# A change to a kernel

A Trainium2 kernel in raw Bass. Each change is traced through the code before it is run; then its result is given, and at the end why.

## The inputs

From the reference program:

~~~python
D_MODEL = 1024
BATCH = 1
SEQ = 256
DEPTH = 2
HEAD_DIM = 64
NSA_HEADS = 8
NSA_GROUPS = 2
NSA_HPG = NSA_HEADS // NSA_GROUPS
CMP_LEN = 32
CMP_STRIDE = 16
CMP_HIDDEN = 256
SEL_BLK = 64
N_SEL = 16
WINDOW = 512
DSA_HEADS = 8
DSA_KV_RANK = 128
IDX_HEADS = 8
IDX_DIM = 64
DSA_TOPK = 256
DIFF_HEADS = 8
DIFF_DIM = 64
D_FF = 4 * D_MODEL
NUM_BUCKETS = 32
MAX_DISTANCE = 128
REL_HEADS = NSA_HEADS + DSA_HEADS
QBLK = 128
N_EVEN = (DEPTH + 1) // 2
N_ODD = DEPTH // 2
ALPHA = (2 * DEPTH) ** 0.25
BETA = (8 * DEPTH) ** -0.25
NEG_INF = -1e30
BIG = 1e9
EPS = 1e-5
NSA_Q = NSA_HEADS * HEAD_DIM
NSA_KV = 2 * NSA_GROUPS * HEAD_DIM
NSA_GATE = NSA_HEADS * 3
DSA_Q = DSA_HEADS * HEAD_DIM
EVEN_SIZES = (NSA_Q, NSA_KV, NSA_KV, NSA_KV, NSA_GATE, DSA_Q, DSA_KV_RANK, IDX_HEADS * IDX_DIM, IDX_DIM, IDX_HEADS)
EVEN_IN = sum(EVEN_SIZES)
EVEN_OUT = NSA_Q + DSA_HEADS * HEAD_DIM
ODD_IN = 3 * DIFF_HEADS * 2 * DIFF_DIM
ODD_OUT = DIFF_HEADS * 2 * DIFF_DIM
DEPTH_2 = 1
CONV_W = 5
def setup_inputs(seed=0):
    out = dict(first_inputs(seed))
    for name, value in second_inputs(seed + 1).items():
        if name != "x":
            out[name + "_2"] = value
    return out
def setup_inputs(seed=0):
    import zlib
    import numpy as np
    out = dict(_drawn_inputs(seed))
    spreads = {}
    factors = {'nsa_pe_k': 19.988,
     'dsa_kv_norm': 8.0,
     'diff_subln': 8.0,
     'dn_out_norm_2': 11.687,
     'q_norm_2': 27.356,
     'k_norm_2': 27.284,
     'norm_mix_post_2': 3.6,
     'norm_mlp_pre_2': 13.642,
     'norm_mlp_post_2': 51.804}
    for name, (base, spread) in spreads.items():
        noise = np.random.default_rng([zlib.crc32(name.encode()), seed]).standard_normal(out[name].shape)
        drawn = base * np.exp(spread * noise) if base else spread * noise
        out[name] = __import__('jax').numpy.asarray(drawn.astype(out[name].dtype))
    for name, factor in factors.items():
        out[name] = (out[name] * factor).astype(out[name].dtype)
    return out
~~~

## The kernel

This version passes the check below. Parts that the changes do not touch are left out, as marked.

~~~python
import math
from contextlib import ExitStack
from functools import partial
import numpy as np
import concourse.bass as bass
from concourse import mybir
F32 = mybir.dt.float32
F32R = mybir.dt.float32r
ALU = mybir.AluOpType
ACT = mybir.ActivationFunctionType
AX_X = mybir.AxisListType.X
ROOTS = "natural_log_exp_and_others"
P = 128
D = 1024
KT = D // P
SEQ = 256
QT = SEQ // P
DFF = 4 * D
# ... lines 19 to 27 left out
CMP_LEN, CMP_STRIDE = 32, 16
# ... lines 29 to 31 left out
HALF = 64
# ... lines 33 to 37 left out
KW = SLOT // D
N_UP = DFF // CW
LAG = 2
US = 4
LEVELS = 7
JOIN = LEVELS - 1
# ... lines 44 to 57 left out
    at = np.where(dist >= 0, t5_bucket(dist), NUM_BUCKETS)
    return np.ascontiguousarray(rows[at].transpose(0, 2, 1))
def square_masks():
# ... lines 61 to 63 left out
    j = i // HALF * HALF + np.arange(HALF)[None, :]
    for back in (0, 1):
        for level in range(JOIN):
# ... lines 67 to 82 left out
for _name, _n in COLUMNS:
    COL_AT[_name] = (sum(n for _, n in COLUMNS[:len(COL_AT)]), _n)
N_COLS = sum(n for _, n in COLUMNS)
# ... lines 86 to 88 left out
        np.eye(P, dtype=np.float32), turn(inputs["c"]), turn(inputs["ada_b"]), turn(inputs["ln_g"]),
# ... lines 90 to 92 left out
class Signal:
    def __init__(self, nc, ctx, engine):
        self.nc, self.ctx, self.engine = nc, ctx, engine
# ... lines 96 to 98 left out
        self.counts, self.on = {}, None
    def stage(self, name):
        if name not in self.sems:
            self.sems[name] = self.ctx.enter_context(self.nc.semaphore(f"{self.engine}_{name}"))
        self.on = name
# ... lines 104 to 127 left out
    def at(self, name, times=1):
# ... lines 129 to 136 left out
    def take(self, e, name, signal, *told, hold=False):
        i = self.free.pop(0)
        if self.emptied[i] is not None:
            of, what = self.emptied[i]
            e.wait_ge(*of.at(*what))
        self.emptied[i] = (signal, told)
        self.by_name[name] = i
        if not hold:
            self.free.append(i)
        return self.t[i]
# ... lines 147 to 158 left out
        self.at, self.top = 0, 0
    def take(self, name, *shape, rows=P, dtype=F32, at=None):
        n = int(np.prod(shape))
        if at is None:
            at, self.at = self.at, self.at + -(-n // 8) * 8
        assert self.base + 4 * (at + n) <= self.end, (name, at, n, (self.end - self.base) // 4)
        self.top = max(self.top, at + n)
        t = self.nc.alloc_sbuf_tensor_at(name, [P, n], dtype, offset=self.base + 4 * at)
        a = t[0:rows, :]
        if len(shape) == 2:
            return a.rearrange("p (a b) -> p a b", a=shape[0])
        if len(shape) == 3:
            return a.rearrange("p (a b c) -> p a b c", a=shape[0], b=shape[1])
        return a
# ... lines 173 to 187 left out
WEIGHTS = [
# ... lines 189 to 191 left out
    *[c_ for i in range(4) for c_ in cols_of("od_w_in", 0, i * CW, D + i * CW, 2 * D + i * CW)],
# ... lines 193 to 200 left out
WIDTH = {"nsa_w2_k": HALF, "nsa_w2_v": HALF, "nsa_w1_k": 256, "nsa_w1_v": 256}
def piece_shape(piece):
    name, _, kind, *at_n = piece
    return (P, KT, sum(at_n[1::2])) if kind == "cols" else (P, at_n[1], WIDTH.get(name, D))
def raw_name(key):
    return "raw_" + (key if isinstance(key, str) else "_".join(str(k) for k in key))
# ... lines 207 to 213 left out
        at, n = at_n
        w = w[:, at * n:at * n + n, :]
    return np.ascontiguousarray(w).reshape(P, -1)
def program(nc, I, out):
    ctx = ExitStack()
    with ctx:
        mem = Memory(nc)
# ... lines 221 to 240 left out
        x_tok = mem.take("x_tok", QT, D)
# ... lines 242 to 257 left out
        n_tok = mem.take("n_tok", QT, D)
        y_tmp = mem.take("y_tmp", QT, D)
# ... lines 260 to 262 left out
        ln_rows = mem.take("ln_rows", 2, D)
        gate_rows = mem.take("gate_rows", 2, D)
# ... lines 265 to 289 left out
        v_cmp = mem.take("v_cmp", 2, HALF)
# ... lines 291 to 304 left out
        w2 = mem.take("w2", 2, 2, HALF, at=spare_at + 3568)
        ik_tok = mem.take("ik_tok", QT, HALF, at=spare_at + 3824)
# ... lines 307 to 315 left out
        late_at = phase_base + 160
        LATE = 9
        all_masks = mem.take("masks", 6 * P + (2 * JOIN + 1) * HALF, at=late_at)
        masks = all_masks[:, 0:6 * P].rearrange("p (a b) -> p a b", a=6)
        half_masks = all_masks[:, 6 * P:].rearrange("p (a b) -> p a b", a=2 * JOIN + 1)
        after = late_at + (6 + 2 * LEVELS) * P
        a_log_row, dtb_row = mem.take("a_log_row", 8, at=after), mem.take("dtb_row", 8, at=after + 8)
        qk_norm_row = mem.take("qk_norm_row", 2, 64, at=after + 16)
        rope = mem.take("rope", 3, 64, at=after + 144)
        meta_x = mem.take("meta_x", D, rows=META, at=after + 336)
# ... lines 326 to 328 left out
        IN2 = MLP1 + 2 * N_UP
        OUT2 = IN2 + 11
        MLP2 = OUT2 + 4
        assert len(WEIGHTS) == MLP2 + 2 * N_UP
        PLACE, BEFORE = [], []
        for c in range(len(WEIGHTS)):
            may = range(2 if c < MLP0 or IN2 + 9 <= c < MLP2 else 3)
# ... lines 336 to 348 left out
        LOADS = [
# ... lines 350 to 353 left out
            *mlp_loads(MLP0, {2 + 2 * i: a for i, a in enumerate(
# ... lines 355 to 357 left out
            *w(IN2, IN2 + 1, IN2 + 2), *raw_("ba"), *w(*range(IN2 + 3, OUT2 + 4)), *w(*range(MLP2, MLP2 + 2 * N_UP))]
# ... lines 359 to 361 left out
        BY_SELF = {("ada", 0, 4 + i // 2, i % 2): (name, LAND_OF[:i].count(name) + 1) for i, name in enumerate(LAND_OF)}
        LAND_BEFORE = {item: [o for o in BY_SELF if BY_SELF[o] == (name, nth - 1)] for item, (name, nth) in BY_SELF.items()}
        LOAD_AT = {item: k for k, item in enumerate(LOADS)}
        RING = [item for item in LOADS if item not in BY_SELF]
        RING_AT = {item: k for k, item in enumerate(RING)}
# ... lines 367 to 390 left out
        def low_made(c):
            return vec.at("low", c)
        def ring_free(item):
            if item[0] == "w":
                return low_made(item[1])
# ... lines 396 to 450 left out
        def keep_running(e, n, *name):
            if n:
                b = ps.take(e, ("idle", *name), pe, "idle", *name)
                for _ in range(n):
                    m = e.matmul(b[:, 0:P], ident, ident, start=True, stop=True)
                m.then_inc(*pe.up("idle", *name))
        def idle_products(e, b, n):
            for _ in range(n):
# ... lines 459 to 461 left out
        ADA_N = {a: n for n, a in enumerate(ADA_ORDER)}
# ... lines 463 to 533 left out
        HALVES = (slice(0, HALF), slice(HALF, P))
        PARTS = ((0, slice(0, P)), (1, slice(P, UC)))
        def project(e, c, dst, n=2):
            e.wait_ge(*low_made(c))
# ... lines 538 to 562 left out
        def ev_tensor(e):
# ... lines 564 to 566 left out
            for n, j in enumerate((0, 2, 1, 3)):
# ... lines 568 to 577 left out
            for i in range(2):
# ... lines 579 to 581 left out
                for t in range(QT):
                    for k in range(4 * i, 4 * i + 4):
                        m = e.matmul(ps.of(("kv", t))[:, 0:P + 8 + HALF], hT[:, k, tok(t)], w_[:, k, :], start=k == 0, stop=k == KT - 1)
# ... lines 585 to 596 left out
            for t in range(QT):
                m = e.transpose(b[0:HALF, tok(t)], ik_tok[:, t, :], ident)
# ... lines 599 to 633 left out
            for i in range(2):
                m = e.matmul(b[0:HALF, 0:30], w2[:, 0, i, :], gel[:, 0, i, :], start=i == 0, stop=i == 1)
# ... lines 636 to 672 left out
        def ev_scalar(e):
# ... lines 674 to 676 left out
            for i, (js, mine) in enumerate((((0, 2), range(0, 4)), ((1, 3), range(4, 6)))):
# ... lines 678 to 680 left out
                e.wait_ge(*landed.at("xT", i + 1))
# ... lines 682 to 700 left out
            for t in range(QT):
                e.activation(ik_tok[:, t, :], ps.of(("kv", t))[:, P + 8:P + 8 + HALF], ACT.Copy).then_inc(
                    *(act.up("ik_tok") if t else act.up()))
            for i in range(2):
                e.wait_ge(*pe.at("product", "raw", i))
                for g in range(2):
                    s_ = ps.of(("raw", i))[HALVES[g], :]
                    e.activation(raw[0:HALF, 2 * i + g, :], s_[:, 0:SEQ], ACT.Copy).then_inc(*act.up())
                    c = e.activation(raw[HALF:P, 2 * i + g, 0:SEQ - 1], s_[:, 1:SEQ], ACT.Copy)
# ... lines 710 to 715 left out
            e.activation(ikT[0:HALF, :], ps.of("ik")[0:HALF, 0:SEQ], ACT.Copy).then_inc(*act.up())
            e.activation(ikT[HALF:P, :], ps.of("ik")[0:HALF, 0:SEQ], ACT.Copy).then_inc(*act.up("ik"))
# ... lines 718 to 750 left out
            for half in range(2):
                c = e.activation(kcT[HALVES[half], :, :], ps.of("kc")[0:HALF, 0:30].rearrange("p (g n) -> p g n", g=2),
# ... lines 753 to 755 left out
            for base in range(0, P, 32):
                c = e.activation(v_cmp[base:base + NCMP, :, :],
                                 ps.of("vc")[0:NCMP, 0:2 * HALF].rearrange("p (g n) -> p g n", g=2), ACT.Copy)
# ... lines 759 to 774 left out
        def ev_vector(e):
# ... lines 776 to 791 left out
            for i in range(2):
# ... lines 793 to 797 left out
                if i:
                    e.wait_ge(*vec.at("mod", 0, i))
                    e.wait_ge(*landed.at("xT", 2))
# ... lines 801 to 892 left out
        def ev_gpsimd(e):
# ... lines 894 to 911 left out
            first = (2 * P - 1 - (P + CMP_LEN - 1)) // CMP_STRIDE + 1
            e.wait_ge(*pool.at("bc_blank"))
            e.wait_ge(*landed.at("bias", 2))
            e.tensor_copy(bc[:, 0:8, 0:first], bias[:, 0:8, P + CMP_LEN - 1::CMP_STRIDE]).then_inc(*pool.up())
# ... lines 916 to 978 left out
        def out_multiply(e, tag, c, src, t, first, last):
            w_ = weights(c)
            for kk, (h_, l_) in enumerate(src):
                for half in range(2):
                    cs = half_cols(half)
                    m = split_mm(e, ps.of((tag, t, half))[:, :], (h_[:, tok(t)], l_[:, tok(t)]),
                                 (w_[0][:, kk, cs], w_[1][:, kk, cs]), first and kk == 0, last and kk == KW - 1)
            return m
        def out_step(e, tag, c, src, first):
            e.wait_ge(*low_made(c))
            for t in range(QT):
                m = out_multiply(e, tag, c, src, t, first, False)
            m.then_inc(*pe.up("used", c))
        def out_half(e, tag, c, src, t, half, last):
            w_, cs = weights(c), half_cols(half)
            for kk, (h_, l_) in enumerate(src):
# ... lines 995 to 997 left out
        def out_tail(e, tag, cs, srcs, second=None, whole=True):
            e.wait_ge(*low_made(cs[0]))
            if whole:
                out_multiply(e, tag, cs[0], srcs[0], 0, False, False)
            for t in range(QT):
                for half, name in enumerate(("out_half", "out")):
# ... lines 1004 to 1007 left out
                    if t == 0 and half == 0:
                        e.wait_ge(*low_made(cs[1]))
# ... lines 1010 to 1028 left out
        def two_values_tensor(e, d):
            h, branch = NSA[2 * d]
            g, c0, i = h // 4, BRANCH[branch][1], h // 2
            v_ = lambda t: v_sw[:, t, c0 + g * HALF:c0 + (g + 1) * HALF]
# ... lines 1033 to 1050 left out
        def attention_tensor(e):
            for d in range(8):
# ... lines 1053 to 1059 left out
                elif d < 3:
                    if d == 1:
                        e.wait_ge(*low_made(7))
# ... lines 1063 to 1090 left out
            for step in range(2, 8 + 4):
# ... lines 1092 to 1111 left out
                if h >= 0:
# ... lines 1113 to 1118 left out
                    e.matmul(ps.of(pair)[HALVES[h % 2], 0:SEQ], w_uv[:, h * HALF:(h + 1) * HALF], olat[:, h % 2, :],
# ... lines 1120 to 1185 left out
        def attention_vector(e):
# ... lines 1187 to 1242 left out
            for h in range(2):
# ... lines 1244 to 1246 left out
                for _ in range(2):
# ... lines 1248 to 1250 left out
            for step in range(2, 8 + 4):
# ... lines 1252 to 1258 left out
                if step < 8:
                    for _ in range(2):
# ... lines 1261 to 1308 left out
        def feature_high(e, by, tag, t, i, dst, halves_, at, rows=P):
# ... lines 1310 to 1312 left out
        def feature_low(e, tag, t, i, dst, halves_, at, rows=P):
# ... lines 1314 to 1329 left out
        def norm_scalar(e, tag, c0):
            g, b = mod_cols[:, 0, :], mod_cols[:, 1, :]
            for t in range(QT):
# ... lines 1333 to 1339 left out
                e.activation(n_tok[:, t, 512:D], y_tmp[:, t, 512:D], ACT.Identity, scale=rstd, bias=shift).then_inc(
# ... lines 1341 to 1418 left out
        def mlp_tensor(e, tag, base, between, behind, beside={}):
            u_of = lambda i: [(uH[:, i % US * KW + k, :], uL[:, i % US * KW + k, :]) for k in range(KW)]
            for step in range(N_UP + LAG):
                if step < N_UP:
                    c = up_at(base, step)
                    b = ps.take(e, ("up", tag, step), act, "relu", tag, step)
                    e.wait_ge(*low_made(c))
# ... lines 1426 to 1498 left out
        def pair_product(e, i, part):
            c = OD + 3 * i + part
            b = ps.take(e, ("pair", i, part), act, "pair", i, part)
            e.wait_ge(*low_made(c))
# ... lines 1503 to 1510 left out
        def diff_tensor(e):
# ... lines 1512 to 1522 left out
            for step in range(STEPS):
# ... lines 1524 to 1558 left out
                if step == 9:
                    e.wait_ge(*low_made(OD_OUT + 1))
# ... lines 1561 to 1685 left out
            lower_weights(e, OD_OUT + 3)
            pair_norm(3)
            for i in (2, 3):
                pair_low(i)
            lower_weights(e, MLP1)
        TT_ROWS = (P, P, META)
        TOK_AT = (META, META + P, 0)
        mem.at = after_cols
        cT = mem.take("cT", 12, L2)
        av = mem.take("av", 3, P)
        ba = mem.take("ba", 3, 16)
        st2 = mem.take("st2", 3, 24)
        ex_row = mem.take("ex_row", 8)
        assert mem.at <= after_cols + 2 * QT * D
        two_at = mem.at = after_cols + 2 * QT * D
        u2T = mem.take("u2T", KT, L2)
        meta_n = mem.take("meta_n", D, rows=META)
        assert mem.at <= ln_at
        conv = mem.take("conv", 12, L2 + 4)
        kv_tok = mem.take("kv_tok", 3, 2, 512)
        z_tok = mem.take("z_tok", QT, 512)
        aqk_at = mem.at
        aqk = mem.take("aqk", 3, 10, 64)
        assert mem.at <= late_at, (mem.at, late_at)
        BUFS = ("a", "qk", "aT", "qk_last", "x", "xT", "w", "bv", "bek", "kdec", "qdec", "s")
        mem.at = two_at
        d1_at = [split_at[i // 4] + i % 4 * 512 for i in range(8)] + [split_at[i // 2] + KT * L2 + i % 2 * 512 for i in range(4)]
        first_bufs = [{n: mem.take(f"d0_{n}", 4, P) for n in BUFS},
                      {n: mem.take(f"d1_{n}", 4, P, at=d1_at[i]) for i, n in enumerate(BUFS)}]
# ... lines 1715 to 1722 stand in the diff
                         for i, n in enumerate(("a", "aT", "w"))},
                      "x": mem.take(f"d{d}_x_meta", 8, META, at=early_at[d] + 3 * 512 + 3 * 64),
                      "kdec": mem.take(f"d{d}_kdec_meta", 4, P, at=after + 336 + d * 512),
                      "bv": last_bufs[d]["bv"], "bek": last_bufs[d]["bek"]} for d in range(2)]
        buf = {(d, t): (meta_bufs if t == 2 else first_bufs if t == d else last_bufs)[d] for d in range(2) for t in range(3)}
        state = [first_bufs[d]["s"] for d in range(2)]
        mem.at = phase_base + 4640
        aT = mem.take("aT", 4, SEQ)
        akT = mem.take("akT", 2, L2)
        rot_at = mem.at
        rot = mem.take("rot", 10, 64)
        sqk = mem.take("sqk", 10, 64)
        rst = mem.take("rst", 3, 10)
        q_scale = mem.take("q_scale", QT, 8)
        o_acc = mem.take("o_acc", QT, 512)
        dst_ = {(d, t): mem.take(f"d{d}{t}_st", 6, 4) for d in range(2) for t in range(3)}
        assert mem.at <= phase_base + 4640 + 2 * SLOT
        za = [mem.take(f"za{i}", 2, L2, at=aqk_at + i * 2 * L2) for i in range(2)]
        paT = [mem.take(f"paT{i}", 2, UC, at=(rot_at, aqk_at + 4 * L2)[i]) for i in range(2)]
        ast = [mem.take(f"ast{i}", 2, 4, at=rot_at + 2 * UC + 8 * i) for i in range(2)]
        assert 4 * L2 + 2 * UC <= 3 * 10 * 64 and 2 * UC + 16 <= 2 * 10 * 64
        mem.at = after_cols
        n_end = mem.take("n_end", QT, D)
        h_end = mem.take("h_end", KT, SEQ)
        post_mlp = mem.take("post_mlp", D)
        st3 = mem.take("st3", QT, 16)
        relu_end = mem.take("relu_end", 2, 512)
        post_mix = mem.take("post_mix", D, at=after + 336)
        post = (post_mix, post_mlp)
        wH, wL = halves(0, KT, L2)
# ... lines 1753 to 1759 left out
        def meta_norm_scalar(e):
# ... lines 1761 to 1763 left out
            rsqrt(e, rms[0:META, 1, 2:3], rms[0:META, 0, 2:3], 1.0 / D, eps6)
# ... lines 1765 to 1776 left out
        def two_norms_scalar(e):
            for t in range(QT):
# ... lines 1779 to 1785 left out
                e.activation(stats[:, t, 20:21], sums[:, 0:1], ACT.Identity, bias=eps6, scale=1.0 / D).then_inc(*act.up())
                e.wait_ge(*vec.at("x", "m1", t, 1))
                e.activation(n_tok[:, t, 512:D], x_tok[:, t, 512:D], ACT.Square, accum_out=sums[:, 1:2]).then_inc(*act.up())
                e.wait_ge(*act.now())
                rsqrt(e, rms[:, 1, t:t + 1], sums[:, 1:2], 1.0 / D, stats[:, t, 20:21], "rms", t)
# ... lines 1791 to 1801 left out
            round_weights(e, IN2 + 1)
        def two_norms_vector(e):
# ... lines 1804 to 1818 left out
            def second_norm(t):
                e.wait_ge(*act.at("rms", t))
                e.tensor_scalar(n_tok[:, t, 512:D], x_tok[:, t, 512:D], rms[:, 1, t:t + 1], None, ALU.mult).then_inc(
# ... lines 1822 to 1835 left out
            lower_weights(e, IN2 + 1)
        def conv_product(e, c, i0):
            e.wait_ge(*low_made(c))
            for i in range(2):
                b = ps.take(e, ("conv", i0 + i), act, "conv", i0 + i)
                if c == IN2 and i == 0:
# ... lines 1842 to 1846 left out
        def rows_product(e, c, name):
            e.wait_ge(*low_made(c))
# ... lines 1849 to 1872 left out
        def in_tensor(e, axial, ahead):
# ... lines 1874 to 1880 left out
            for n, i0 in enumerate((4, 6, 0, 2, 8, 10)):
                conv_product(e, IN2 + n, i0)
# ... lines 1883 to 1891 left out
            e.wait_ge(*low_made(IN2 + 6))
            for t in range(3):
                b = ps.take(e, ("akv", t), act, "akv", t)
                m = token_product3(e, weights(IN2 + 6), CW, w_split, slice(TOK_AT[t], TOK_AT[t] + P), b[:, 0:CW])
                m.then_inc(*pe.up("akv", t))
            pe.also("used", IN2 + 6)
            norm_sums(e, 1)
            norm_sums(e, 0)
            rows_product(e, IN2 + 7, "aq0")
            steps_of(ahead, 1)
            rows_product(e, IN2 + 8, "aq1")
            steps_of(ahead, 2)
            rows_product(e, IN2 + 9, "z0")
            rows_tensor(e, 0)
            steps_of(ahead, 1)
            rows_product(e, IN2 + 10, "z1")
# ... lines 1908 to 1916 left out
        def in_scalar(e, axial, ahead):
# ... lines 1918 to 1926 left out
            conv_copies(IN2, 4)
            conv_copies(IN2 + 1, 6)
            silu(1)
            conv_copies(IN2 + 2, 0)
            conv_copies(IN2 + 3, 2)
            silu(0)
            conv_copies(IN2 + 4, 8)
            conv_copies(IN2 + 5, 10)
            round_weights(e, IN2 + 8)
# ... lines 1936 to 1951 left out
            for half in range(2):
                round_weights(e, IN2 + 9 + half)
# ... lines 1954 to 1962 left out
            for half in range(2):
# ... lines 1964 to 1966 left out
                if half == 0:
                    rows_scalar(e, 0)
                    steps_of(ahead, 1)
                    round_weights(e, OUT2)
# ... lines 1971 to 1973 left out
        def in_vector(e, axial, ahead):
# ... lines 1975 to 1987 left out
            lower_weights(e, IN2 + 2)
            lower_weights(e, IN2 + 3)
            taps(1)
            lower_weights(e, IN2 + 4)
            lower_weights(e, IN2 + 5)
# ... lines 1993 to 2000 left out
            for c in range(IN2 + 6, IN2 + 9):
# ... lines 2002 to 2028 left out
            lower_weights(e, IN2 + 9)
            steps_of(ahead, 2)
            lower_weights(e, IN2 + 10)
# ... lines 2032 to 2035 left out
            lower_weights(e, OUT2)
# ... lines 2037 to 2056 left out
        def steps_of(axial, n):
            for _ in range(n):
# ... lines 2059 to 2065 left out
            return b[0:C, :].rearrange("p (h c) -> p h c", h=4)[:, :, 0:C if n is None else n]
        def per_head(c):
            return c.unsqueeze(2).broadcast_to([c.shape[0], 4, P])
        def by_half(b, rows, n, at=0, groups=4):
            return b[rows, at:at + groups * HALF].rearrange("p (g c) -> p g c", g=groups)[:, :, 0:n]
        def halves_of(k, B, C, real, back):
            if not real:
                return (slice(0, C),), None, None, B["x"][0:C], B["w"][0:C, :, 0:C]
            x = B["x"].rearrange("p a b -> p (a b)").rearrange("p (g c) -> p g c", g=8)
            w = B["w"].rearrange("p a b -> p (a b)")[:, 0:4 * HALF].rearrange("p (g c) -> p g c", g=4)
            return HALVES, HALVES[back], HALVES[1 - back], x, w
        def turns(real, l):
            return real and l < JOIN - 1
        before = {(0, 0): (0, 2), (0, 1): (0, 0), (1, 1): (1, 2), (1, 0): (1, 1)}
        def delta_tensor(e, d, t, first):
            C, back, cols_, real, v_ = of_chunk(d, t)
            k = (d, t)
            B, S = buf[k], state[d]
            n_levels = LEVELS if real else 4
            M1 = masks[0:C, back, 0:C]
            parts, near, far, xs, ws = halves_of(k, B, C, real, back)
            N = HALF if real else C
            at = lambda h: slice(h * HALF, h * HALF + N)
            g = ba[0:C, t, 8 + 4 * d:12 + 4 * d]
            four = lambda b: [b[0:C, h * P:h * P + C] for h in range(4)]
            b = ps.take(e, ("gc", k), act, "e_tot_in", k)
            e.wait_ge(*vec.at("bg"))
            if t == 2:
                e.wait_ge(*landed.at("late", LATE))
# ... lines 2095 to 2101 stand in the diff
            n = P if real else C
            b = ps.take(e, ("R", k), act, "a", k)
            e.wait_ge(*act.at("w", k))
            for h in range(4):
                m = e.transpose(b[0:n, h * P:h * P + C], B["w"][0:C, h, 0:n], ident[0:C, 0:C])
            m.then_inc(*pe.up("R", k))
            yield
            b = ps.take(e, ("K", k), vec, "a", k)
            e.wait_ge(*vec.at("l2", 0))
            for h, o in enumerate(four(b)):
                m = e.matmul(o, cT[:, 4 + h, cols_], cT[:, 4 + h, cols_], start=True, stop=True)
            m.then_inc(*pe.up("K", k))
            yield
            b = ps.take(e, ("aT", k), act, "aT", k)
            e.wait_ge(*vec.at("a", k))
            for h, o in enumerate(four(b)):
                m = e.transpose(o, B["a"][0:C, h, 0:C], ident[0:C, 0:C])
            m.then_inc(*pe.up("aT", k))
            yield
            if k == (0, 2):
                keep_running(e, 6, "x", k)
            for l in range(1, n_levels):
                b = ps.take(e, ("w", k, l), vec, "w", k, l)
                e.wait_ge(*vec.at("x", k, l - 1))
                if l == 1:
                    e.wait_ge(*act.at("aT", k))
                for h in range(4):
                    if l == JOIN:
                        m = e.matmul(b[far, at(h)], B["aT"][near, h, far], xs[near, h, :], start=True, stop=True)
                    else:
                        for r in parts:
                            m = e.matmul(b[r, at(h)], B["aT"][r, h, r], xs[r, h, :], start=True, stop=True)
# ... lines 2134 to 2136 left out
                e.wait_ge(*vec.at("xT", k, l - 1))
                b = ps.take(e, ("xT", k, l), vec, "xT", k, l)
                for h in range(4):
                    if l == JOIN:
                        m = e.matmul(b[near, at(h)], ws[far, h, :], B["xT"][far, h, far], start=True, stop=True)
# ... lines 2142 to 2145 left out
                    if not turns(real, l):
                        for r in parts:
                            m = e.matmul(b[r, at(4 + h)], ws[r, h, :], xs[r, 4 + h, :], start=True, stop=True)
                m.then_inc(*pe.up("xT", k, l))
                yield
            if real:
                b = ps.take(e, ("qk", k), vec, "qk", k)
                for h, o in enumerate(four(b)):
# ... lines 2154 to 2158 left out
                e.wait_ge(*vec.at("xT", k, n_levels - 1))
                for h, o in enumerate(four(b)):
                    m = e.matmul(o, B["bek"][:, h, :], B["xT"][:, h, :], start=True, stop=True)
# ... lines 2162 to 2164 left out
            if real:
                e.wait_ge(*act.at("nw", k))
                e.wait_ge(*vec.at("s", before[k]))
            else:
                e.wait_ge(*vec.at("xT", k, n_levels - 1))
                e.wait_ge(*act.at("rows", k))
            for h in range(4):
                o = b[0:C, tok(h)]
                m = e.matmul(o, B["xT"][:, h, :] if real else xs[:, 4 + h, :], B["bv"][0:C, h, :], start=True, stop=not real)
                if real:
                    m = e.matmul(o, B["x"][:, h, :], S[:, h, :], start=False, stop=True)
            m.then_inc(*pe.up("vn", k))
            yield
            if real:
                b = ps.take(e, ("o", k), vec, "o_acc", k)
                e.wait_ge(*pool.at("qdec", k))
                e.wait_ge(*act.at("vn", k))
                e.wait_ge(*vec.at("qk", k))
                for h in range(4):
                    e.matmul(b[:, tok(h)], B["qdec"][:, h, :], S[:, h, :], start=True, stop=False)
                    m = e.matmul(b[:, tok(h)], B["qk"][:, h, :], B["bek"][:, h, :], start=False, stop=True)
                m.then_inc(*pe.up("o", k))
                if not first:
                    return
            else:
                e.wait_ge(*act.at("vn", k))
            b = ps.take(e, ("s", k), vec, "s", k)
            e.wait_ge(*act.at("kdec", k))
            for h in range(4):
                m = e.matmul(b[:, tok(h)], B["kdec"][0:C, h, :], B["bek"][0:C, h, :], start=True, stop=True)
            m.then_inc(*pe.up("s", k))
            yield
        def delta_scalar(e, d, t, first):
            C, back, cols_, real, v_ = of_chunk(d, t)
            k = (d, t)
            B, S, st = buf[k], state[d], dst_[k]
            n_levels = LEVELS if real else 4
# ... lines 2202 to 2208 stand in the diff
                        *(act.up(*told) if h == 3 else act.up()))
            b = ps.of(("gc", k))
            e.wait_ge(*pe.at("gc", k))
            e.activation(gc[0:C], b[0:C, 0:4], ACT.Copy).then_inc(*act.up("gc", k))
            e.activation(e_last, b[:, 4:8], ACT.Exp).then_inc(*act.up())
            e.activation(e_tot[0:C], b[0:C, 4:8], ACT.Copy).then_inc(*act.up("e_tot_in", k))
            e.wait_ge(*act.at("gc", k))
            e.activation(B["w"][0:C, :, 0:n], gc[0:C].unsqueeze(2).broadcast_to([C, 4, n]), ACT.Copy).then_inc(*act.up("w", k))
            e.wait_ge(*vec.at("e_tot", k))
            e.activation(e_tot[0:C], e_tot[0:C], ACT.Exp).then_inc(*act.up())
            e.activation(e_gc[0:C], gc[0:C], ACT.Exp).then_inc(*act.up("e_gc", k))
            yield
            e.wait_ge(*vec.at("R", k))
            if real:
                e.activation(B["qdec"], ps.of(("R", k))[:, :].rearrange("p (h c) -> p h c", h=4), ACT.Exp).then_inc(*act.up("qdec", k))
            e.activation(v_("a"), v_("a"), ACT.Exp, scale=-1.0).then_inc(*act.up("a", k))
            yield
            if k == (0, 2):
                round_weights(e, OUT2 + 1)
            if k == (0, 0):
# ... lines 2229 to 2234 stand in the diff
            yield
            for l in range(1, n_levels):
                if l == rows_level:
                    if not first:
                        e.wait_ge(*pe.at("s", (d, 2)))
                    e.wait_ge(*vec.at("bg", k))
                    if real:
                        scaled_rows("bv", 1, beta)
                    else:
                        scaled_rows("bv", 1, beta, "rows", k)
                yield
                if l == rows_level:
                    if real:
                        scaled_rows("bek", 0, bg, "rows", k)
                if l == rows_level + 1 and first:
                    scaled_rows("kdec", 0, e_tot, "kdec", k)
                yield
            if real:
                e.wait_ge(*pe.at("nw", k))
                e.activation(B["x"], by_head(ps.of(("nw", k)), P), ACT.Copy, scale=-1.0).then_inc(*act.up("nw", k))
                yield
            e.wait_ge(*pe.at("vn", k))
            if t == 2:
                e.wait_ge(*low_made(OUT2 + 1))
            e.activation(B["bek"][0:C], by_head(ps.of(("vn", k)), C, P), ACT.Copy).then_inc(*act.up("vn", k))
            yield
            if real and not first:
                return
            yield
        def delta_vector(e, d, t, first):
            C, back, cols_, real, v_ = of_chunk(d, t)
            k = (d, t)
            B, S, st = buf[k], state[d], dst_[k]
            n_levels = LEVELS if real else 4
            gc, e_tot, e_gc, e_last, bg = (st[:, i, :] for i in range(5))
            beta = ba[0:C, t, 4 * d:4 * d + 4]
            parts, near, far, xs, ws = halves_of(k, B, C, real, back)
            N = HALF if real else C
            level = lambda l, back_, r: wide(half_masks[r, JOIN * back_ + l, 0:N])
            def turn_inverse(l):
                e.wait_ge(*vec.at("x", k, l))
                e.transpose(xs[:, 4:8, :].rearrange("p a b -> p (a b)"), xs[:, 0:4, :].rearrange("p a b -> p (a b)")).then_inc(
                    *vec.up("xT", k, l))
            e.wait_ge(*act.at("e_tot_in", k))
            e.tensor_tensor(e_tot[0:C], e_tot[0:C], gc[0:C], ALU.subtract).then_inc(*vec.up("e_tot", k))
            e.wait_ge(*act.at("e_gc", k))
            e.tensor_tensor(bg[0:C], e_gc[0:C], beta, ALU.mult).then_inc(*vec.up("bg", k))
            yield
            Rv = ps.of(("R", k))[:, :].rearrange("p (h c) -> p h c", h=4)
            e.wait_ge(*pe.at("R", k))
            for h in range(4):
                e.scalar_tensor_tensor(B["a"][0:C, h, 0:C], Rv[0:C, h, 0:C], gc[0:C, h:h + 1], masks[0:C, 2 + back, 0:C],
                                       ALU.subtract, ALU.max).then_inc(*vec.up())
                if real:
                    e.scalar_tensor_tensor(B["qk"][0:C, h, 0:C], Rv[0:C, h, 0:C], gc[0:C, h:h + 1], masks[0:C, 4 + back, 0:C],
                                           ALU.subtract, ALU.min).then_inc(*vec.up())
            vec.also("R", k)
            yield
            K = ps.of(("K", k))
            e.wait_ge(*act.at("a", k))
            e.wait_ge(*pe.at("K", k))
            for h in range(4):
                e.scalar_tensor_tensor(B["a"][0:C, h, 0:C], K[0:C, h * P:h * P + C], beta[:, h:h + 1], B["a"][0:C, h, 0:C],
                                       ALU.mult, ALU.mult).then_inc(*vec.up())
# ... lines 2299 to 2304 stand in the diff
                lower_weights(e, OUT2 + 1)
            if not real:
                e.wait_ge(*act.at("aT", k))
                e.tensor_tensor(xs[:, 4:8, :], B["aT"][0:C, :, 0:C], level(0, back, parts[0]), ALU.mult).then_inc(*vec.up())
            n_x = 4 if real else 8
            vec.also("x0", k)
            e.wait_ge(*vec.at("x0", k))
            e.tensor_tensor(xs[:, 0:n_x, :], half_masks[0:C, 2 * JOIN, 0:N].unsqueeze(1).broadcast_to([C, n_x, N]), xs[:, 0:n_x, :],
                            ALU.subtract).then_inc(*vec.up("x", k, 0))
            if real:
                turn_inverse(0)
            else:
                vec.also("xT", k, 0)
            yield
            for l in range(1, n_levels):
                b = ps.of(("w", k, l))
                e.wait_ge(*pe.at("w", k, l))
                if l == JOIN:
                    e.tensor_copy(ws[far], by_half(b, far, N)).then_inc(*vec.up("w", k, l))
                else:
                    e.tensor_tensor(ws, by_half(b, slice(0, C), N), level(l, 1 - back, slice(0, C)), ALU.mult).then_inc(*vec.up("w", k, l))
                yield
                b = ps.of(("xT", k, l))
                e.wait_ge(*pe.at("xT", k, l))
                if l == JOIN:
                    e.tensor_scalar(B["xT"][near, :, far], by_half(b, near, N), -1.0, None, ALU.mult).then_inc(*vec.up("xT", k, l))
                elif l == JOIN - 1:
                    e.tensor_tensor(xs[near, 0:4, :], xs[near, 0:4, :], by_half(b, near, N), ALU.subtract).then_inc(*vec.up("x", k, l))
                    for r in parts:
                        e.tensor_tensor(B["xT"][r, :, r], xs[r, 4:8, :], by_half(b, r, N, 4 * HALF), ALU.subtract).then_inc(*vec.up())
                    vec.also("xT", k, l)
                elif l == n_levels - 1:
                    e.tensor_tensor(xs[:, 4:8, :], xs[:, 4:8, :], by_half(b, slice(0, C), N, 4 * HALF), ALU.subtract).then_inc(
                        *vec.up("xT", k, l))
                elif turns(real, l):
                    e.tensor_tensor(xs[:, 0:4, :], xs[:, 0:4, :], by_half(b, slice(0, C), N), ALU.subtract).then_inc(*vec.up("x", k, l))
                    turn_inverse(l)
                else:
                    e.tensor_tensor(xs, xs, by_half(b, slice(0, C), N, 0, 8), ALU.subtract).then_inc(*vec.up("x", k, l))
                    vec.also("xT", k, l)
                yield
            if real:
                e.wait_ge(*act.at("qk", k))
                e.wait_ge(*pe.at("qk", k))
                e.tensor_tensor(B["qk"], B["qk"], by_head(ps.of(("qk", k)), P), ALU.mult).then_inc(*vec.up("qk", k))
                yield
            yield
            if real:
                e.wait_ge(*pe.at("o", k))
                b = ps.of(("o", k))[:, :]
                if first:
                    e.tensor_copy(o_acc[:, t, :], b).then_inc(*vec.up("o_acc", k))
                else:
                    e.tensor_tensor(o_acc[:, t, :], o_acc[:, t, :], b, ALU.add).then_inc(*vec.up("o_acc", k))
                    return
            b = ps.of(("s", k))
            e.wait_ge(*pe.at("s", k))
            if real:
                for h in range(4):
                    e.scalar_tensor_tensor(S[:, h, :], S[:, h, :], e_last[:, h:h + 1], b[:, tok(h)], ALU.mult,
                                           ALU.add).then_inc(*vec.up())
                vec.also("s", k)
# ... lines 2367 to 2373 stand in the diff
                for k, start in [c for c in waiting if c[1] == n]:
                    live.append(ahead if k == (0, 0) else chunks(*k, k[1] == 2 or k[0] == k[1]))
                waiting = [c for c in waiting if c[1] > n]
                steps, done, left = (2 if n < 6 or n % 2 else 1), 0, []
                for i, c in enumerate(live):
                    if next(c, "end") != "end":
                        left.append(c)
                    while done * len(live) < steps * (i + 1):
                        next(axial, None)
                        done += 1
                live = left
                n += 1
            for _ in axial:
                pass
        AXIAL = [(pair, t) for pair in range(4) for t in range(QT)]
        def axial_tensor(e):
            for t in range(3):
                r = TT_ROWS[t]
                yield
                yield
                yield
                yield
                if t < 2:
                    b = ps.take(e, ("aT", t), act, "aT", t)
                    e.wait_ge(*pool.at("rot", t))
                    for i in range(4):
                        m = e.transpose(b[:, tok(i)], rot[:, 2 * i:2 * i + 2, :].rearrange("p a b -> p (a b)"), ident)
                    m.then_inc(*pe.up("aT", t))
                b = ps.take(e, ("akT", t), act, "akT", t)
# ... lines 2403 to 2405 left out
            for step in range(len(AXIAL) + 2):
                u = step - 2
                if u >= 0:
# ... lines 2409 to 2414 left out
                    for kt in range(3):
                        r = TT_ROWS[kt]
                        for i, lo in enumerate(HALVES):
# ... lines 2418 to 2434 left out
                if u < len(AXIAL):
# ... lines 2436 to 2440 left out
                    for i, lo in enumerate(HALVES):
                        e.matmul(ps.of(("alogits", u, i))[:, 0:L2], aT[lo, pair, tok(t)], akT[lo, pair // 2, :],
                                 start=True, stop=True).then_inc(*pe.up("alogits", u, i))
                    yield
        def axial_scalar(e):
# ... lines 2446 to 2449 left out
            for t in range(3):
# ... lines 2451 to 2461 left out
                if t < 2:
                    e.wait_ge(*pe.at("aT", t))
                    e.activation(aT[:, :, tok(t)], ps.of(("aT", t))[:, :].rearrange("p (a b) -> p a b", a=4), ACT.Copy).then_inc(
                        *act.up("aT", t))
# ... lines 2466 to 2479 left out
                    if u >= 2:
                        e.wait_ge(*pe.at("avalues", u - 2))
                    for i in range(2):
                        b, p_ = ps.of(("aturn", u, i)), paT[u % 2][:, i, :]
                        e.wait_ge(*pe.at("aturn", u, i))
                        e.activation(p_[:, 0:SEQ], b[:, 0:SEQ], ACT.Copy).then_inc(*act.up())
                        e.activation(p_[0:META, SEQ:UC], b[0:META, SEQ:UC], ACT.Copy).then_inc(
                            *(act.up("paT", u) if i else act.up()))
                    yield
                u = step
                if u < len(AXIAL):
                    pair, t = AXIAL[u]
                    z, st = za[u % 2], ast[u % 2]
                    if u >= 2:
                        e.wait_ge(*pe.at("aturn", u - 2, 1))
                    e.wait_ge(*vec.at("amax", u))
                    for i in range(2):
                        h = 2 * pair + i
                        e.activation(z[:, i, :], ps.of(("alogits", u, i))[:, 0:L2], ACT.Exp, bias=st[:, i, 0:1],
                                     scale=q_scale[:, t, h:h + 1], accum_out=st[:, i, 1:2]).then_inc(*act.up("ae", u, i))
                    for i in range(2):
                        e.wait_ge(*vec.at("arecip", u, i))
                        e.activation(z[:, i, :], z[:, i, :], ACT.Copy, scale=st[:, i, 2:3]).then_inc(*act.up("ap", u, i))
                    yield
        def rotate_vector(e, t):
            r, h0 = TT_ROWS[t], 0 if t < 2 else 8
            e.wait_ge(*act.at("rot_square", t))
            e.tensor_reduce(rst[0:r, 0, h0:10], sqk[0:r, h0:10, :], AX_X, ALU.add).then_inc(*vec.up("rot_sum", t))
        def blank_gpsimd(e, d, t):
# ... lines 2509 to 2514 stand in the diff
            e.wait_ge(*pool.now())
            e.wait_ge(*act.at("qdec", (d, t)))
            e.tensor_tensor(B["qdec"], B["qdec"], cT[:, 0:4, rows_of(t)], ALU.mult).then_inc(*pool.up("qdec", (d, t)))
        def rotate_gpsimd(e, t):
            r, h0 = TT_ROWS[t], 0 if t < 2 else 8
            x_, sq_ = aqk[0:r, t, h0:10, :], sqk[0:r, h0:10, :]
            n = 10 - h0
            k_ = x_[:, n - 2:n, :]
            e.wait_ge(*pool.now())
            e.wait_ge(*act.at("rot_square", t))
            if t < 2:
                e.tensor_tensor(x_[:, 0:8, :], x_[:, 0:8, :], qk_norm_row[0:r, 0:1, :].broadcast_to([r, 8, 64]), ALU.mult).then_inc(
                    *pool.up())
            e.tensor_tensor(k_, k_, qk_norm_row[0:r, 1:2, :].broadcast_to([r, 2, 64]), ALU.mult).then_inc(*pool.up("rot_k", t))
            e.wait_ge(*act.at("rot_root", t))
            e.wait_ge(*pool.at("rot_k", t))
            e.tensor_tensor(k_, k_, rst[0:r, 1, 8:10].unsqueeze(2).broadcast_to([r, 2, 64]), ALU.mult).then_inc(*pool.up("rot_in", t))
            if t < 2:
                e.tensor_scalar(q_scale[:, t, :], rst[:, 1, 0:8], SCALE, None, ALU.mult).then_inc(*pool.up("q_scale", t))
            turned = lambda v: v.rearrange("p n (a s d) -> p n a s d", a=2, s=2)
            lo_, hi_ = (turned(x_)[:, :, :, i, :] for i in range(2))
            o_lo, o_hi = (turned(rot[0:r, h0:10, :])[:, :, :, i, :] for i in range(2))
            tmp, tmp2 = (sq_[:, :, 32 * i:32 * i + 32].rearrange("p n (a d) -> p n a d", a=2) for i in range(2))
            cos, sin = (rope[0:r, t, 32 * i:32 * i + 32].rearrange("p (a d) -> p a d", a=2).unsqueeze(1).broadcast_to([r, n, 2, 16])
                        for i in range(2))
            e.wait_ge(*vec.at("rot_sum", t))
            e.wait_ge(*pool.at("rot_in", t))
            e.tensor_tensor(tmp, hi_, sin, ALU.mult).then_inc(*pool.up())
            e.tensor_tensor(tmp2, lo_, sin, ALU.mult).then_inc(*pool.up("rot_sin", t))
# ... lines 2544 to 2588 left out
        def end_tensor(e):
            out_begin(e, "y2")
            for n, i in enumerate((2, 3)):
                e.wait_ge(*vec.at("o", "axial", 2 * i + 1))
                out_step(e, "y2", OUT2 + n, heads_of(i), n == 0)
# ... lines 2594 to 2601 left out
            out_tail(e, "y2", (OUT2 + 2, OUT2 + 3), (heads_of(0), heads_of(1)))
# ... lines 2603 to 2617 left out
        def post_norm_scalar(e, tag, t, beside=()):
            st = st3[:, t, :]
            for half in range(2):
# ... lines 2621 to 2623 left out
                if half == 0:
                    scale = 1.0 / D if tag == "y2" else st[:, 11:12]
# ... lines 2626 to 2636 left out
        def mlp_length_scalar(e):
            for t in range(QT):
# ... lines 2639 to 2642 left out
                e.activation(st[:, 9:10], st[:, 8:9], ACT.Ln, bias=eps6[:, 0:1], scale=1.0 / D).then_inc(*act.up())
# ... lines 2644 to 2647 left out
                e.activation(st[:, 11:12], st[:, 11:12], ACT.Copy, scale=1.0 / D).then_inc(*act.up("mlp_length", t))
        def end_scalar(e):
# ... lines 2650 to 2653 left out
            round_weights(e, OUT2 + 2)
# ... lines 2655 to 2658 left out
            round_weights(e, OUT2 + 3)
# ... lines 2660 to 2686 left out
        def end_vector(e):
# ... lines 2688 to 2698 left out
            lower_weights(e, OUT2 + 2)
# ... lines 2700 to 2703 left out
            lower_weights(e, OUT2 + 3)
# ... lines 2705 to 2798 left out
        def row_loads(e, ln):
# ... lines 2800 to 2803 left out
            for i, name in enumerate(("ln_g", "ln_b")):
                e.dma_start(ln_rows[:, i, :], I[name][ln // 2, ln % 2].partition_broadcast(P)).then_inc(*landed.up("ln_rows"))
        def early_loads(e):
            e.dma_start(hT[:, 0:4, :], I["xT"][:, 0:4, :]).then_inc(*landed.up("xT"))
        def second_loads(e):
            e.dma_start(hT[:, 4:8, :], I["xT"][:, 4:8, :]).then_inc(*landed.up("xT"))
# ... lines 2810 to 2840 left out
        BESIDE = {2: early_loads, 4: second_loads, LOAD_AT["ada", 0, 5, 0]: lambda e: gate_load(e, 0, 0), LOAD_AT["ada", 0, 6, 1]: compression_loads, LOAD_AT["ada", 0, 8, 0]: mixer_loads,
# ... lines 2842 to 2845 left out
                  LOAD_AT["w", MLP1 + 8]: late_loads, LOAD_AT["w", OUT2 + 2]: post_mix_load,
                  LOAD_AT["w", MLP2 + 4]: post_mlp_load}
        DELTA_ENDS = {("w", OUT2 + 2): lambda: pe.at("xT", (0, 1), LEVELS - 1), ("w", OUT2 + 3): lambda: pe.at("xT", (1, 0), LEVELS - 1),
                      ("w", MLP2): lambda: pe.at("o", (0, 1)), ("w", MLP2 + 1): lambda: pe.at("o", (1, 0))}
        def sync(e):
            e.dma_start(cols_t, I["columns"][:, :]).then_inc(*landed.up("cols"))
            for k, item in enumerate(LOADS):
# ... lines 2853 to 2873 left out
        for engine in (tensor, scalar, vector, gpsimd, sync):
# ... lines 2875 to 2889 left out
def prepare(inputs):
# ... lines 2891 to 2893 left out
    arrays["xT"] = np.ascontiguousarray(np.asarray(inputs["x"])[0].T.reshape(KT, P, SEQ).transpose(1, 0, 2))
# ... lines 2895 to 2898 left out
    for i, piece in enumerate(WEIGHTS):
# ... lines 2900 to 2907 left out
def kernel(**inputs):
# ... lines 2909 to 2914 left out
    out = nc.dram_tensor("out", (1, SEQ, D), F32, kind="ExternalOutput").ap()
# ... lines 2916 to 2918 left out
~~~

## The check

Each version is built for the chip and then run in the instruction-level simulator with its race detector on. The run must end, and the outputs must be finite and agree with the reference within bounds. A version can fail by a data race, a semaphore race, a deadlock, NaN or inf, wrong values, a read of memory that it has not written, or a refusal by the build. The simulator fills memory that was never written with NaN and refuses most reads of bytes that still belong to an earlier tile. The race detector takes semaphore waits and drains, with what follows from them, as order. Queue order serves between TensorE's matmuls and transposes, except in the row-tile case below; on another engine it does not order a compute instruction's write after an earlier compute instruction's read, whatever the distance. It also counts as data races, when nothing orders them, two engines on one PSUM bank and 32-partition quadrant, reads included; two matmuls from different row tiles of one tiling mode into one bank and quadrant; and two Pool instructions in which different Q7 cores both read or both write the same 16 partitions, the cores being counted from each operand's start partition. A wait on an engine's compute instruction covers its earlier compute instructions. Most reads of SBUF or PSUM bytes last written under another tensor's name are refused, padding included.

## Change 1, to the kernel above

~~~diff
--- before.py
+++ after.py
@@ -1715,8 +1715,8 @@
         assert mem.at <= two_at + KT * L2 + D + 12 * (L2 + 4)
         early_at = [RING_ENDS[(RING_AT["w", OUT2 + 2] + d) % SLOTS] - SLOT for d in range(2)]
         late_bufs = [RING_ENDS[(RING_AT["w", OUT2 + 4] + d) % SLOTS] - SLOT for d in range(2)]
-        last_bufs = [{**{n: mem.take(f"d{d}_{n}_last", 4, P, at=early_at[d] + i * 512) for i, n in enumerate(("a", "aT", "w"))},
-                      **{n: mem.take(f"d{d}_{n}_last", 4, P, at=late_bufs[d] + i * 512) for i, n in enumerate(("x", "xT", "bek", "qdec"))},
+        last_bufs = [{**{n: mem.take(f"d{d}_{n}_last", 4, P, at=early_at[d] + i * 512) for i, n in enumerate(("a", "qdec", "w"))},
+                      **{n: mem.take(f"d{d}_{n}_last", 4, P, at=late_bufs[d] + i * 512) for i, n in enumerate(("x", "xT", "bek", "aT"))},
                       "bv": mem.take(f"d{d}_bv_last", 4, P, at=after_cols + 8 * L2 + d * 512),
                       "qk": first_bufs[d]["qk_last"]} for d in range(2)]
         meta_bufs = [{**{n: mem.take(f"d{d}_{n}_meta", 4, META, at=early_at[d] + 3 * 512 + i * 64)
@@ -2095,7 +2095,7 @@
                 e.wait_ge(*act.at("kv_tok", 1, 1))
                 e.wait_ge(*low_made(IN2 + 10))
             elif not first:
-                e.wait_ge(*low_made(OUT2 + 1))
+                e.wait_ge(*low_made(IN2 + 10))
             e.matmul(b[0:C, 0:4], M1, g, start=True, stop=True)
             e.matmul(b[:, 4:8], ones[0:C, :], g, start=True, stop=True).then_inc(*pe.up("gc", k))
             yield
@@ -2202,7 +2202,7 @@
             gc, e_tot, e_gc, e_last, bg = (st[:, i, :] for i in range(5))
             beta = ba[0:C, t, 4 * d:4 * d + 4]
             n = P if real else C
-            rows_level = 1 if first else 3
+            rows_level = 1 if first else 4
             def scaled_rows(name, kv, scale, *told):
                 for h in range(4):
                     e.activation(B[name][0:C, h, :], kv_tok[0:C, t, kv, tok(h)], ACT.Copy, scale=scale[0:C, h:h + 1]).then_inc(
@@ -2229,6 +2229,8 @@
                 e.activation(B["qk"], B["qk"], ACT.Exp).then_inc(*act.up("qk", k))
             yield
             e.wait_ge(*pe.at("aT", k))
+            if real and not first:
+                e.wait_ge(*low_made(OUT2 + 1))
             e.activation(v_("aT"), by_head(ps.of(("aT", k)), C), ACT.Copy).then_inc(*act.up("aT", k))
             if real and k != (0, 0):
                 e.activation(B["qk"], B["qk"], ACT.Exp).then_inc(*act.up("qk", k))
@@ -2299,6 +2301,8 @@
             vec.also("a", k)
             yield
             e.wait_ge(*vec.at("a", k))
+            if real and not first:
+                e.wait_ge(*low_made(OUT2 + 1))
             for r in parts:
                 e.tensor_tensor(xs[r, 0:4, :], B["a"][r, :, r], level(0, 1 - back, r), ALU.mult).then_inc(*vec.up())
             if k == (0, 2):
@@ -2367,7 +2371,7 @@
             else:
                 e.tensor_copy(S, by_head(b, P)).then_inc(*vec.up("s", k))
             yield
-        CHUNKS = (((0, 2), 0), ((1, 2), 0), ((0, 0), 0), ((1, 1), 0), ((0, 1), 4), ((1, 0), 4))
+        CHUNKS = (((0, 2), 0), ((1, 2), 0), ((0, 0), 0), ((1, 1), 0), ((0, 1), 1), ((1, 0), 2))
         def beside_axial(chunks, axial, ahead):
             live, waiting, n = [], list(CHUNKS), 0
             while live or waiting:
@@ -2509,6 +2513,8 @@
             back = d
             e.wait_ge(*pool.now())
             e.wait_ge(*act.at("w", (d, t)))
+            if d != t:
+                e.wait_ge(*low_made(OUT2 + 1))
             e.memset(buf[d, t]["xT"][HALVES[1 - back], :, HALVES[back]], 0.0).then_inc(*pool.up("blank", (d, t)))
         def decay_gpsimd(e, d, t):
             B = buf[d, t]
~~~

### Trace

1. The hunks, in order.
 - Hunk 1 exchanges two last-chunk buffers for chunks (0,1) and (1,0). `qdec` moves to `early_at[d] + 512`, and `aT` moves to `late_bufs[d] + 3*512`.
 - Hunk 2 changes the `gc` wait for non-first chunks from `low_made(OUT2 + 1)` to `low_made(IN2 + 10)`.
 - Hunk 3 moves `rows_level` from 3 to 4 for non-first chunks.
 - Hunk 4 adds a ScalarE wait on `low_made(OUT2 + 1)` before the last chunks' `aT` copy.
 - Hunk 5 adds the same wait on VectorE before the first write of `xs`.
 - Hunk 6 starts (0,1) at beat 1 and (1,0) at beat 2, instead of 4 and 4.
 - Hunk 7 adds the same wait on Pool before the `xT` blank.

2. Slot geometry. `KW = SLOT // D`, and the late slot holds four blocks of 4*128 = 512 words, so it needs 2048 words. With D = 1024 and KW = 2 that gives SLOT = 2048. An early slot then holds three blocks at 0, 512 and 1024, and the meta buffers from 1536. After the change the block at words 512..1023 of the early slot is `qdec`. No word inside a slot is given twice: the meta blocks start at 3*512, and the late slot has `x`, `xT`, `bek`, `aT` at 0, 512, 1024, 1536. The exchange costs no space.

3. Are the slots' earlier tenants gone when the last chunks begin? `SLOTS` is defined in a line left out. Early slots belong to ring positions OUT2+2 and OUT2+3, late slots to OUT2+4 and OUT2+5. They can be distinct only with four or more slots. With four, the tenants before are IN2+9 and IN2+10 (early) and OUT2 and OUT2+1 (late). The wait on `low_made(IN2 + 10)` then suits `a`, `qdec` and `w`. More slots would make those tenants older. Every write to `w`, `a` or `qdec` follows PE `gc` or VectorE `R`, so this side closes.

4. Late-slot writes: does each carry the later wait?
 - `aT` is written by ScalarE after the new wait in hunk 4.
 - `x` and the diagonal blocks of `xT` are written by VectorE after the wait in hunk 5.
 - The off-diagonal blank of `xT` is written by Pool after the wait in hunk 7.
 - `bek` is written in `scaled_rows("bek", ...)` later on the same ScalarE program, whose sequencer has already passed hunk 4's wait.
 - `x` for `nw` is later still.
 - The meta chunk's `bek` keeps its own `if t == 2: e.wait_ge(*low_made(OUT2 + 1))`.
 All covered.

5. Can the new waits deadlock? VectorE makes `lower_weights(e, OUT2 + 1)` in chunk (0,2)'s fourth step, beat 3. ScalarE rounds it in (0,2)'s third step, beat 2. Chunk (0,1) starts at beat 1, so its fourth step is at beat 4 on both engines; (1,0) is at beat 5. Each wait stands after its producer in program order. Pool's wait looks for VectorE beat 3; the order of Pool's calls is left out, so nothing more is claimed for it. No cycle is visible.

6. Row scaling at level 4: does it meet its source in time? Level 4 begins at step 4 + 2*3 = 10, so beat 11 for (0,1) and 12 for (1,0). It waits for `pe.at("s", (d, 2))`. The meta chunk has four levels: steps 4 to 9 are the levels, `vn` is at 10 and `s` at 11. TensorE issues `s` for (0,2) in beat 11 before the later chunks, and it needs ScalarE's `kdec` and `vn` from beats up to 10. `bek` and `bv` shared with the meta chunk are therefore not overwritten early. `bek` follows in the next step, well before level 6 ends. Closed.

7. State order. Chunk (0,1) must read `S` after (0,0) updates it. The wait `e.wait_ge(*vec.at("s", before[k]))` with `before[(0,1)] = (0,0)` remains. (0,0) stands earlier in `live` and began a beat sooner. Its VectorE `s` is at beat 18, and its TensorE `s` product comes before (0,1)'s `vn`. The same holds for (1,0), two beats later than (1,1). Closed.

8. `qk_last` is now written by VectorE in the `R` step without the former OUT2+1 gate. It lies in `first_bufs`, not in a ring slot: d0's copy starts at `two_at + 3*512`, d1's at `split_at[0] + 3*512`. Neighbouring first-chunk buffers in those areas are already written one or more beats before, behind the same PE `R` type of wait. No dependency on OUT2+1 appears there.

9. The other end of the early slot: who overwrites it, and when? The sync queue's table has
 `("w", OUT2 + 2): lambda: pe.at("xT", (0, 1), LEVELS - 1)` and
 `("w", OUT2 + 3): lambda: pe.at("xT", (1, 0), LEVELS - 1)`.
 The early slots are exactly the slots of OUT2+2 and OUT2+3, as `early_at` uses `RING_AT["w", OUT2 + 2] + d`. The wait is for TensorE's level-6 `xT` product. Before the change, the early slot held `a`, `aT`, `w`: the last readers were `B["aT"][near, h, far]` in the level-6 `w` product and `ws[far, h, :]` in the level-6 `xT` product. Both were covered by that wait. `DELTA_ENDS` is not in the diff.

10. Does `qdec` outlive that point? For (0,1), `qdec` is written in step 1, multiplied by Pool in `decay_gpsimd`, and read by
 `e.matmul(b[:, tok(h)], B["qdec"][:, h, :], S[:, h, :], start=True, stop=False)`.
 That product comes after `nw` and `vn`, and itself waits for `act.at("vn", k)`, which follows the `vn` product. So PE `xT` level 6 is counted at least three dependent exchanges before `qdec` is read: ScalarE's `nw` copy, the `vn` products, and ScalarE's `vn` copy.

11. Does the load touch those bytes? An OUT2 piece has KW rows of D words, which `out_multiply` reads as `kk` up to KW-1 and both half columns. It fills 2*1024 = 2048 words, so words 512..1023 are included. The DMA write of OUT2+2 thus overlaps `d0_qdec_last`, and OUT2+3 overlaps `d1_qdec_last`.

12. Could another wait save it? `ring_free` for a weight returns `low_made` of an earlier tenant, which is long past. The waits on the o products stand only at MLP2 and MLP2+1, behind OUT2+2 and OUT2+3 in `LOADS`. The sync loop body is left out, but the printed table assigns OUT2+2 its explicit end, the level-6 `xT` product. That wait covers earlier TensorE instructions, not the later `o` product. Sync's issue order does not order TensorE, and per the Trainium skill's DMA page an HWDGE DMA proceeds on the SDMA engines once issued.

13. Late slots: `aT` there is last read at level 6, while the loads MLP2 and MLP2+1 wait for `o`. That side is covered with room to spare.

14. Weighing. The early-start waits, row timing and state chain close. The exchange lengthens the life of an early-slot block from level 6 to the `o` product, while its refill still waits only for level 6. The DMA write and the matmul read of `qdec` are unordered on every schedule, for both directions. The forecast is a data race at the OUT2+2 load against the (0,1) `o` product. A stale-name read or wrong values are the secondary symptoms if the bytes land first.

Verdict before the run: it fails with a data race (chance of passing: 5 in 100).

### Result

The version failed with a data race.

~~~text
RaceCondition: Single-core race (core 0)
WRITE(ring3_58) without proper synchronization with prior op WRITE(d0_qdec_last_173) which is Pool instruction #120, but this WRITE is only synchronized with Pool instructions through #116. The current op is SDMA packets on HWDGE queue of SP (qSPDynamicHW) engines 0,1,2,3,4,5,6,7,8,9,10,11,12,13,14,15 (#195 on engine 0).
Prior Instruction I-12662 :  PL TensorTensor wait:S[scalar_delta]>=51 out=[dt.float32@d0_qdec_last_173_set:[[512, 128], [1, 512]]] in=[dt.float32@d0_qdec_last_173_set:[[512, 128], [1, 512]], dt.float32@cT_137_set+144:[[3264, 128], [272, 4], [1, 128]]] op=AluOpType.mult  update:S[gpsimd_two]++1
Current Instruction I-13029 :  SP DMACopy wait:S[tensor_delta]>=124 out=[dt.float32@ring3_58_set:[[2048, 128], [1, 2048]]] in=[dt.float32@chunks_set+27525120:[[2048, 128], [1, 2048]]] queue=qSPDynamicHW mode=Copy oob_is_err=True cce_op=AluOpType.bypass single_packet=False ant_dge_precooked=True  update:S[in_ring3]+=16
~~~

## Trying a fix

Steps 9 to 12 found this: the SP write of ring3_58 waits only for tensor_delta 124, so it knows Pool through #116, while #120 writes d0_qdec_last_173. Both loads need the `o` waits. The earlier start may also leave the (0,1) `o_acc` add without its producer's wait.

~~~diff
--- before.py
+++ after.py
@@ -2360,4 +2360,5 @@
                     e.tensor_copy(o_acc[:, t, :], b).then_inc(*vec.up("o_acc", k))
                 else:
+                    e.wait_ge(*vec.at("o_acc", (1 - d, t)))
                     e.tensor_tensor(o_acc[:, t, :], o_acc[:, t, :], b, ALU.add).then_inc(*vec.up("o_acc", k))
                     return
@@ -2852,5 +2853,5 @@
                   LOAD_AT["w", MLP1 + 8]: late_loads, LOAD_AT["w", OUT2 + 2]: post_mix_load,
                   LOAD_AT["w", MLP2 + 4]: post_mlp_load}
-        DELTA_ENDS = {("w", OUT2 + 2): lambda: pe.at("xT", (0, 1), LEVELS - 1), ("w", OUT2 + 3): lambda: pe.at("xT", (1, 0), LEVELS - 1),
+        DELTA_ENDS = {("w", OUT2 + 2): lambda: pe.at("o", (0, 1)), ("w", OUT2 + 3): lambda: pe.at("o", (1, 0)),
                       ("w", MLP2): lambda: pe.at("o", (0, 1)), ("w", MLP2 + 1): lambda: pe.at("o", (1, 0))}
         def sync(e):
~~~

Each `o` product waits for Pool's `qdec` and is its last reader, so both loads now follow every use. Nothing printed before `o` needs OUT2+2 or OUT2+3. The added VectorE wait names an instruction already issued: the copy of (1,1) at beat 18, before the add of (0,1) at beat 19. No space changes. The remaining risk is another order that the early start removed in left-out lines. Chance of passing: 82 in 100.

The patched version passed the check.

The run confirms that both `o` waits close the race and end without deadlock; the version was not run on a chip. The patch cures the fault and keeps the early start and the exchange. It gives up the overlap of the two loads with the work between level 6 and `o`. Returning `qdec` to the late slot would do too, but undo the exchange. The `o_acc` wait was not tested alone. That the add of (0,1) lacked order rests on left-out axial lines, which may supply it.

## Why change 1 failed

The deciding rule is the message's: overlapping writes issued by different engines need a wait that covers the earlier one. Before the change `qdec` lay in the late slot, whose refill at MLP2 waits for `pe.at("o", (0, 1))`; the level-6 wait was enough for `a`, `aT` and `w`.

The Trainium skill's DMA page says that DMA engines do not wait on semaphores and that any such wait happens on the issuing sequencer before dispatch, so on a chip weights can overwrite `qdec`, or Pool can overwrite weights (not run).

The trace in hindsight. The forecast was right. Steps 9 to 11 decided it and hold. The message names another partner than step 14's `o` product: the Pool multiply of step 10, whose completion TensorE awaits only before that product, so both accesses were exposed. Step 3 rested on an unseen `SLOTS`, step 5 on Pool's unseen call order, and step 12 on the unseen sync loop body; the printed wait value supports step 12. The failing run stopped at (0,1), so the (1,0) race was not reported; the patched version moves both waits and passes. Step 7 put VectorE's `s` of (0,0) at beat 18, but `beside_axial` takes (0,0) from `ahead`, on which `in_vector` already has `steps_of(ahead, 2)`, so that `s` comes at least two beats earlier; its conclusion about `S` stands. Step 7 followed `S` but not `o_acc`: (0,1) adds to what (1,1) wrote. With the start at beat 4, VectorE's `qk` of (0,1), which the `o` product awaits, came after that copy; with the start at beat 1 it comes before.

To carry over. When a buffer moves into a ring slot, compare the last access of the buffer, writes by other engines included, with the wait of the load that next refills that slot.
